# A change to a kernel

A Trainium2 kernel in Tile. Each change is traced through the code before it is run; then its result is given, and at the end why.

## The inputs

From the reference program:

~~~python
D_MODEL = 1024
BATCH = 1
SEQ = 512
DEPTH = 2
CHUNK = 64
Q_BLOCK = 128
PLE_DIM = 256
MLA_HEADS = 4
MLA_NOPE = 64
MLA_ROPE = 32
MLA_V = 64
MLA_Q_RANK = 192
MLA_KV_RANK = 128
ROPE_THETA = 10000.0
DIFF_HEADS = 4
DIFF_QK = 64
DIFF_V = 2 * DIFF_QK
SB_HEADS = 4
SB_D = 64
REL_BUCKETS = 32
REL_MAX_DIST = 128
N_EXPERTS = 16
N_GROUPS = 4
EXPERTS_PER_GROUP = N_EXPERTS // N_GROUPS
TOP_K = 2
D_EXPERT = 512
MLA_IN = MLA_Q_RANK + MLA_KV_RANK + MLA_ROPE
DIFF_IN = 2 * DIFF_HEADS * 2 * DIFF_QK + DIFF_HEADS * DIFF_V
SB_IN = 3 * SB_HEADS * SB_D
D_IN = MLA_IN + DIFF_IN + SB_IN
D_MIX = MLA_HEADS * MLA_V + DIFF_HEADS * DIFF_V + SB_HEADS * SB_D
DEEPNORM_ALPHA = (2 * DEPTH) ** 0.25
DEEPNORM_BETA = (8 * DEPTH) ** -0.25
EPS = 1e-5
NEG_INF = -1e30
kernel_name = "hybrid_chunk_causal_mla_diff_stickbreak_moe"
~~~

The reference program's inputs, by name, type and shape:

~~~text
x: float32 [1, 512, 1024]
p: float32 [2, 1, 512, 256]
positions: int32 [1, 512]
w_in: float32 [2, 1024, 2656]
mla_q_norm: float32 [2, 192]
mla_w_uq: float32 [2, 192, 384]
mla_kv_norm: float32 [2, 128]
mla_w_ukv: float32 [2, 128, 512]
diff_lambda_q1: float32 [2, 64]
diff_lambda_k1: float32 [2, 64]
diff_lambda_q2: float32 [2, 64]
diff_lambda_k2: float32 [2, 64]
diff_subln: float32 [2, 128]
rel_bias: float32 [32, 4]
w_o: float32 [2, 1024, 1024]
ln1_g: float32 [2, 1024]
ln1_b: float32 [2, 1024]
router_w: float32 [1024, 16]
router_b: float32 [16]
w_gate: float32 [2, 16, 1024, 512]
w_up: float32 [2, 16, 1024, 512]
w_down: float32 [2, 16, 512, 1024]
ple_proj: float32 [2, 256, 1024]
ple_gate: float32 [2, 1024, 1024]
ln2_g: float32 [2, 1024]
ln2_b: float32 [2, 1024]
~~~

## The kernel

This version passes the check below. Parts that the changes do not touch are left out, as marked.

~~~python
import math
from contextlib import ExitStack
from fractions import Fraction
import concourse.bass as bass
import concourse.tile as tile
from concourse import mybir
from concourse._compat import with_exitstack
F32 = mybir.dt.float32
F32R = mybir.dt.float32r
BF = mybir.dt.bfloat16
I32 = mybir.dt.int32
U32 = mybir.dt.uint32
AF = mybir.ActivationFunctionType
OP = mybir.AluOpType
# ... lines 15 to 17 left out
L, S, D, NT = 2, 512, 1024, 4
NE, DE = 16, 512
ALPHA = (2 * L) ** 0.25
LINE = 640
CAP = 112
# ... lines 23 to 34 left out
def constants():
# ... lines 36 to 51 left out
    for x in range(LINE):
        rel = x - 511
        onehot[[b for t, b in STEPS if t is None or rel >= t][-1], x] = 1.0
# ... lines 55 to 67 left out
def tile_kernel(ctx, tc, A, out):
    nc = tc.nc
    V, SC, PE, G = nc.vector, nc.scalar, nc.tensor, nc.gpsimd
    f32 = lambda ap: ap.bitcast(F32)
    one = ctx.enter_context(tc.tile_pool(name="one", bufs=1))
    w2 = ctx.enter_context(tc.tile_pool(name="w2", bufs=5))
    w4 = ctx.enter_context(tc.tile_pool(name="w4", bufs=4))
    sm = ctx.enter_context(tc.tile_pool(name="sm", bufs=4))
    ps = ctx.enter_context(tc.tile_pool(name="ps", bufs=2, space=bass.MemoryType.PSUM))
    dr = ctx.enter_context(tc.tile_pool(name="dr", bufs=1, space=bass.MemoryType.DRAM))
    FLEX = (10, 13)
    MRING = [(4, 6), (14, 15), (5, 7)]
    TEMP = 11
    LAST = 8
    TPOS = 3
    SLOTS = [i for i in range(15) if i not in (*FLEX, TEMP, LAST)]
    RA = one.tile([128, len(SLOTS), 2048], F32R, name="RA")
    NRAW = 3
    RAW = one.tile([128, NRAW, 2048], F32, name="RAW")
    VB = one.tile([128, 4096], F32, name="VB")
    CT = one.tile([128, C_KEEP], F32, name="CT")
    IDB = one.tile([128, 128], BF, name="IDB")
    STB = one.tile([128, 128], BF, name="STB")
    CHB = one.tile([128, 64], BF, name="CHB")
    IOB = one.tile([128, 128], BF, name="IOB")
    TRB = one.tile([128, 128], BF, name="TRB")
    ONB = one.tile([128, 128], BF, name="ONB")
# ... lines 95 to 100 stand in the diff
    lnp = ctx.enter_context(tc.tile_pool(name="lnp", bufs=1))
    RW = one.tile([128, 8, 32], F32R, name="RW")
    RB = one.tile([128, 16], F32, name="RB")
    ID = CT[:, C_ID:C_ID + 128]
    col = lambda k: CT[:, k:k + 1]
    bias_d = dr.tile([4, 128, 1280], F32, name="bias_d")
    row_d = dr.tile([4, LINE], F32, name="row_d")
    line_d = dr.tile([4, 128, LINE], F32, name="line_d")
    tab_d = dr.tile([3, 16, 512], F32, name="tab_d")
# ... lines 110 to 116 stand in the diff
    def trp():
        return ps.tile([128, 4, 128], F32, tag="tr", name="trp")
    def after(later, earlier, wait=mybir.DependencyClass.NoSync):
        for e in earlier:
            tc.add_manual_dep(later.ins, e.ins.name, mybir.DependencyInfo(wait, mybir.DependencyReason.DATA),
                              reason="order")
    def hint(label):
        E = mybir.EngineType
        tc.mark_branch_hint_location(label, "LikelyTaken", engines=[E.PE, E.DVE, E.Activation, E.Pool, E.SP])
    def R(slot, off, n, k=None):
        ap = (RA[:, SLOTS.index(slot)] if slot in SLOTS else state[f"slot{slot}"])[:, off:off + n]
        return ap.rearrange("p (k n) -> p k n", k=k) if k else ap
    def bc(src, n):
        return bass.AP(tensor=src.tensor, offset=src.offset, ap=[[0, 128], [1, n]])
    def column(src, n):
        return bass.AP(tensor=src.tensor, offset=src.offset, ap=[[1, n], [1, 1]])
    k512 = lambda t: t.rearrange("p (k c) -> p k c", c=512)
    k256 = lambda t: t.rearrange("p (k c) -> p k c", c=256)
    tsl = lambda t: slice(t * 128, (t + 1) * 128)
    def take(name, dtype, tag="LN"):
        state[name] = lnp.tile([128, 2048], dtype, name=name, tag=tag)
    state = {"ring": [0, 1, 2], "hold": [], "first": [], "copies": []}
    take("LN", F32)
    def raw_chunk(pieces, n):
        i = state["ring"].pop(0)
        state["ring"].append(i)
        t = (RAW[:, i] if i < NRAW else state[f"raw{i}"])[:, :n]
        for view, src in pieces:
            d = nc.sync.dma_start(view(t), src)
            state["last_load"] = d
            if state["hold"]:
                after(d, state["hold"], mybir.DependencyClass.Sync)
        return t
    def split(src, hi, lo, scale=None):
        if scale is None:
            return [SC.copy(hi, src), V.tensor_sub(lo, src, f32(hi))]
        return [SC.activation(hi, src, AF.Copy, scale=scale),
                V.scalar_tensor_tensor(lo, src, scale, f32(hi), op0=OP.mult, op1=OP.subtract)]
    def convert(raw, pair, n):
        hi, lo = R(pair[0], 0, n), R(pair[1], 0, n)
        for a in range(0, n, 1024):
            b = min(n, a + 1024)
            after(SC.copy(hi[:, a:b], raw[:, a:b]), state["copies"])
            after(V.tensor_sub(lo[:, a:b], raw[:, a:b], f32(hi[:, a:b])), state["first"])
        return hi, lo
    def chunk512(src, pair):
        hi, lo = convert(raw_chunk([(k512, src)], 2048), pair, 2048)
        return k512(hi), k512(lo)
    def mm3(o, sh, sl, mh, ml, start, stop):
        PE.matmul(o, sh, mh, start=start, stop=False)
        PE.matmul(o, sh, ml, start=False, stop=False)
        return PE.matmul(o, sl, mh, start=False, stop=stop)
    HS = (0, 1, 2, 3)
    def hT(part, k):
        return R(HS[2 * part + k // 4], (k % 4) * 512, 512)
    def rows_to_T(row, t, tags=("tr", "tr")):
        subs, his = [], []
        for g in range(2):
            p = acc(tags[g]).rearrange("p (j n) -> p j n", j=4)
            for j in range(4):
                PE.transpose(p[:, j], row[:, tsl(4 * g + j)], ID)
            hi, lo = [R(HS[2 * i + g], 0, 2048, 4)[:, :, tsl(t)] for i in range(2)]
            done = split(p, hi, lo)
            subs.append(done[1])
            his.append(done[0])
        return subs, his
    def base(t, a=0, b=1024):
        return VB[:, t * 1024 + a:t * 1024 + b]
    VD = VB[:, :2048].rearrange("p (t n) -> p t n", t=4)
    VS = VB[:, 2048:3072].rearrange("p (t n) -> p t n", t=4)
    VM = RAW[:, 2, 1024:].rearrange("p (t n) -> p t n", t=4)
    SC.dma_start(CT, A["consts"][:, :C_KEEP])
    masks = w4.tile([128, C_ALL - C_KEEP], F32, name="masks", tag="w4")
    SC.dma_start(masks, A["consts"][:, C_KEEP:])
    pos = A["positions"]
    place = lambda t: base((t + 2) % NT)
    loads = []
    for t in range(NT):
        if t == 1:
            first_raw = raw_chunk([(k256, A["w_in"][0].rearrange("(k p) c -> p k c", p=128)[:, :, 2400:2656])], 2048)
            loads.append(state["last_load"])
        d = nc.sync.dma_start(place(t), A["x"][0, tsl(t), :])
        after(d, loads[-1:] if t else [])
# ... lines 200 to 210 left out
    W_IN = [A["w_in"][l].rearrange("(k p) c -> p k c", p=128) for l in range(L)]
    def first_chunks(l):
        raw = first_raw if l == 0 else raw_chunk([(k256, W_IN[l][:, :, 2400:2656])], 2048)
        hi, lo = convert(raw, (5, 7), 2048)
        return k256(hi), k256(lo)
    def value_chunks(l):
        return [chunk512(W_IN[l][:, 4 * i:4 * i + 4, 1376:1888], ((4, 6), (5, 7))[i]) for i in range(2)]
    def layer_params(l):
        q = G if l == 0 else nc.sync
# ... lines 220 to 226 left out
        lv = w2.tile([128, 4, 64], F32, name="lv", tag="w2")
# ... lines 228 to 231 left out
        V.tensor_reduce(le, lv[:, 0:4:2], axis=AX.X, op=OP.add)
        return gq, le
    first = first_chunks(0)
    MAGIC = 1.5 * 2.0 ** 23
    def nearest(o, x, unit):
        V.tensor_scalar(o, x, MAGIC * unit, None, op0=OP.add)
        V.tensor_scalar(o, o, -MAGIC * unit, None, op0=OP.add)
    def axpy(o, x, s, y):
        V.scalar_tensor_tensor(o, x, s, y, op0=OP.mult, op1=OP.add)
    def rotary_tables():
        p64 = w2.tile([128, 64], I32, name="p64", tag="w2")
        G.dma_start(p64, bass.AP(tensor=pos.tensor, offset=pos.offset, ap=[[0, 16], [64, 8], [1, 64]]))
        ag = w4.tile([128, 10, 64], F32, name="ag", tag="w4")
        ang, t0, d1, d2, r0, hh, mm_, ll, kk = (ag[:, i] for i in range(9))
        V.tensor_copy(ang, p64)
        V.tensor_scalar(ang, ang, col(K_INV), None, op0=OP.mult)
# ... lines 248 to 260 left out
        V.tensor_scalar(ll, d1, c1[2], None, op0=OP.mult)
# ... lines 262 to 276 left out
        SC.activation(cos_t, cos_t, AF.Sin, scale=-1.0, bias=halfpi)
        V.tensor_scalar(neg_t, sin_t, -1.0, None, op0=OP.mult)
        for i, t in enumerate((cos_t, neg_t, sin_t)):
            G.dma_start(tab_d[i].rearrange("f (c n) -> (f c) n", c=8), t)
    def router_weights():
        rwr = w2.tile([128, 8, 16], F32, name="rwr", tag="w2")
        G.dma_start(rwr, A["router_w"].rearrange("(k p) e -> p k e", p=128))
        split(rwr, RW[:, :, :16], RW[:, :, 16:])
        G.dma_start(RB, bc(A["router_b"], 16))
    def bias_lines():
        relb = sm.tile([32, 4], F32, name="relb", bufs=1)
        G.dma_start(relb, A["rel_bias"])
        oneh = w4.tile([32, LINE], F32, name="oneh", tag="w4")
        G.dma_start(oneh, A["onehot"])
        ln = w4.tile([4, LINE], F32, name="ln", tag="w4")
        for a, b in ((0, 512), (512, LINE)):
            p = acc()
            PE.matmul(p[:4, :b - a], relb, oneh[:, a:b], start=True, stop=True)
# ... lines 295 to 299 left out
    def position_flag():
        prow = w2.tile([1, 512], I32, name="prow", tag="w2")
        G.dma_start(prow, bass.AP(tensor=pos.tensor, offset=pos.offset, ap=[[512, 1], [1, 512]]))
        it = w2.tile([1, 512], I32, name="it", tag="w2")
        G.iota(it, pattern=[[-1, 512]], base=0, channel_multiplier=0)
        after(V.tensor_tensor(it, it, prow, op=OP.add), state["first"])
        V.tensor_tensor(it, it, prow[:, 0:1].to_broadcast([1, 512]), op=OP.bitwise_xor)
        df = w2.tile([1, 512], F32, name="df", tag="w2")
        V.tensor_scalar(df, it, 0.0, None, op0=OP.not_equal)
        mxd = sm.tile([1, 1], F32, name="mxd", bufs=1)
        V.tensor_reduce(mxd, df, axis=AX.X, op=OP.max)
# ... lines 311 to 313 left out
    def relative_bias(flag):
        for qb in range(4):
            n = 128 * (qb + 1)
            G.dma_start(bias_d[:, :, B_AT[qb]:B_AT[qb] + n].rearrange("h p n -> p h n"),
# ... lines 318 to 320 left out
        with tc.If(odd > 0):
            kf = state["LN"][:, :1024].rearrange("p (a n) -> p a n", a=2)
            rel = state["LN"][:, 1024:].rearrange("p (a n) -> p a n", a=2)
            made = w4.tile([128, 2, 512], F32, name="made", tag="w4")
            sums = [w4.tile([128, 2, 512], F32, name="sums4", tag="w4") for _ in range(2)]
# ... lines 326 to 339 left out
            for qb in range(4):
# ... lines 341 to 344 left out
                G.memset(made[:, 0, :n], 1.0)
                for i, (_, b) in enumerate(STEPS):
                    here, beyond = made[:, i % 2, :n], made[:, 1 - i % 2, :n]
                    if i + 1 < len(STEPS):
                        G.tensor_scalar(beyond, rel[:, 0, :n], float(STEPS[i + 1][0]), None, op0=OP.is_ge)
                        G.tensor_tensor(here, here, beyond, op=OP.subtract)
# ... lines 351 to 357 left out
    for l in range(L):
# ... lines 359 to 379 left out
        ring = [(4, 6), (5, 7)]
        def turn(ring=ring):
            ring.append(ring.pop(0))
            return ring[-1]
        def in_chunk(ranges, pair=None):
# ... lines 385 to 390 left out
            hi, lo = convert(raw_chunk(pieces, 8 * n), pair or turn(), 8 * n)
# ... lines 392 to 397 left out
        def proj_qk(q0, k0, qslot, kslot, ko, pair=None):
# ... lines 399 to 423 left out
        def to_PT(P, n, eng):
# ... lines 425 to 428 left out
            src = p.rearrange("p a b -> p (a b)")[:, :n]
# ... lines 430 to 434 left out
        def attend_sb(j, heads):
            av = acc("av")
# ... lines 437 to 456 left out
        def attend_diff(h, heads, pending=None):
# ... lines 458 to 461 left out
            if h % 2 == 0:
                LN = state["LN"]
                nc.sync.dma_start(LN[:, :1280], bias_d[h])
                bias = [LN[:, B_AT[qb]:B_AT[qb] + 128 * qb + 128] for qb in range(4)]
            else:
                bt = w2.tile([128, 512], F32, name="bt", tag="w2")
                LN = state["LN"]
# ... lines 469 to 495 left out
            on = w2.tile([128, 4, 128], F32, name="on", tag="w2")
# ... lines 497 to 518 left out
        def project_mla():
# ... lines 520 to 522 left out
            split(pa1, cq[0][0], cq[0][1], gq[:, 0:1])
            sq = w4.tile([128, 2, 512], F32, name="sq", tag="w4")
# ... lines 525 to 527 left out
            split(pa2, cq[1][0], cq[1][1], gq[:, 1:2])
            SC.activation(sq[:64, 1], pa2[:64], AF.Square)
            ROPE = RAW[:, 2, :1024].rearrange("p (a n) -> p a n", a=2)
# ... lines 531 to 534 left out
            kr = w4.tile([128, 2, 512], F32, name="kr", tag="w4")
# ... lines 536 to 539 left out
            split(kr[64:96, 0], MQK[0][2][64:96], MQK[0][3][64:96])
            for h in range(1, 4):
                G.dma_start(R(h, 1024, 1024)[64:96], R(0, 1024, 1024)[64:96])
            ckg = w2.tile([128, 512], F32, name="ckg", tag="w2")
            SC.activation(ckg, pb, AF.Copy, scale=gq[:, 2:3])
            sqk = w2.tile([128, 512], F32, name="sqk", tag="w2")
            SC.activation(sqk, pb, AF.Square)
            return ROPE, (sq, sqk, ckg)
        def latent_norm(sq, sqk, ckg):
            stp = acc("s")
            for t in range(NT):
                PE.matmul(stp[:, 4 + t:5 + t], sqk[:, tsl(t)], ONF[:, :1], start=True, stop=True)
            for t in range(NT):
                PE.matmul(stp[:, t:t + 1], sq[:, 0, tsl(t)], ONF[:, :1], start=True, stop=False)
                PE.matmul(stp[:, t:t + 1], sq[:64, 1, tsl(t)], ONF[:64, :1], start=False, stop=True)
            nv = sm.tile([128, 8], F32, name="nv", bufs=1)
            V.tensor_scalar(nv[:, :4], stp[:, :4], 1.0 / 192, EPS, op0=OP.mult, op1=OP.add)
            V.tensor_scalar(nv[:, 4:], stp[:, 4:8], 1.0 / 128, EPS, op0=OP.mult, op1=OP.add)
            nr = sm.tile([128, 8], F32, name="nr", bufs=1)
            G.tensor_tensor(nr, nv, HALF, op=OP.pow)
            V.tensor_scalar(rsq[:, 0], nr[:, :4], 96 ** -0.5, None, op0=OP.mult)
            V.tensor_scalar(rsq[:, 1], nr[:, :4], -(96 ** -0.5), None, op0=OP.mult)
            dg = w2.tile([128, 4, 128], F32, name="dg", tag="w2")
            for t in range(NT):
                V.tensor_scalar(dg[:, t], ID, nr[:, 4 + t:5 + t], None, op0=OP.mult)
            prb = acc("s")
            PE.matmul(prb, ONF, dg.rearrange("p t n -> p (t n)"), start=True, stop=True)
            V.tensor_tensor(ckg, ckg, prb, op=OP.mult)
            split(ckg, ck[0], ck[1])
        def up_mla(ROPE):
            uq, ukv = A["mla_w_uq"][l], A["mla_w_ukv"][l]
            raw = raw_chunk([(lambda t: t[:, 0:384], uq[0:128]), (lambda t: t[:64, 384:768], uq[128:192]),
                             (lambda t: t[64:, 384:768], uq[0:64]), (lambda t: t[:, 768:1280], ukv)], 1280)
            UN, UR, UKV = [], [], []
            for s_ in turn():
# ... lines 575 to 578 left out
            rq = raw[:, :768].rearrange("p (k h n) -> p k h n", k=2, h=4)
            for kt in range(2):
                split(rq[:, kt, :, 64:96], UR[0][:, kt], UR[1][:, kt])
                split(rq[:, kt, :, 0:64], UN[0][:, kt], UN[1][:, kt])
            rk = raw[:, 768:].rearrange("p (h s n) -> p s h n", s=2, h=4)
            for i in range(2):
                split(rk[:, i], UKV[0][:, i], UKV[1][:, i])
            p = acc()
            for kt in range(2):
                mm3(p, m2(UR[0][:, kt]), m2(UR[1][:, kt]), cq[kt][0], cq[kt][1], kt == 0, kt == 1)
            qs = RAW[:, 2, 1024:].rearrange("p (a n) -> p a n", a=2)
# ... lines 590 to 593 left out
            split(qs[:, 0], qr_hl[0], qr_hl[1])
            for h in range(4):
                G.dma_start(R(h, 0, 1024)[64:96], R(10, 1024, 1024)[32 * h:32 * h + 32])
            return UN, UKV
        def up_rest(UN, UKV):
            for j in range(2):
                p = acc()
# ... lines 601 to 603 left out
                for o in range(2):
                    split(p[64 * o:64 * o + 64], MQK[2 * j + o][0][:64], MQK[2 * j + o][1][:64])
            for j in range(2):
                p = acc()
                mm3(p, m2(UKV[0][:, 0, 2 * j:2 * j + 2]), m2(UKV[1][:, 0, 2 * j:2 * j + 2]), ck[0], ck[1], True, True)
                for o in range(2):
                    split(p[64 * o:64 * o + 64], MQK[2 * j + o][2][:64], MQK[2 * j + o][3][:64])
            for t in range(NT):
                p = acc()
                mm3(p[:, :256], ck[0][:, tsl(t)], ck[1][:, tsl(t)], m2(UKV[0][:, 1]), m2(UKV[1][:, 1]), True, True)
                SC.copy(VM[:, t], p[:, :256])
        def attend_mla(qb):
            n = 128 * (qb + 1)
            av = acc("av").rearrange("p (j n) -> p j n", j=4)
            for j in range(2):
                pts = []
                for o in range(2):
                    h = 2 * j + o
                    s = scores(*MQK[h], qb, rows=96)
                    PE.matmul(s[:, n - 64:n], IDB, CHB, start=False, stop=True)
# ... lines 624 to 627 left out
                    P = w2.tile([128, 512], F32, name="P", tag="w2")
                    z = sm.tile([128, 1], F32, name="z")
                    exps.append(SC.activation(P[:, :n], s[:, :n], AF.Exp, bias=nb, scale=rsq[:, 0, qb:qb + 1],
# ... lines 631 to 635 left out
                for kb in range(qb + 1):
                    for o in range(2):
                        PE.matmul(av[64 * o:64 * o + 64, j], VM[:, kb, (2 * j + o) * 64:(2 * j + o + 1) * 64],
                                  pts[o][:, tsl(kb)], start=kb == 0, stop=kb == qb)
            for j in range(2):
                split(av[:, j], MIX[j][0][:, tsl(qb)], MIX[j][1][:, tsl(qb)])
# ... lines 642 to 647 left out
        def zero_sums():
            if l > 0:
                return
            zero = w4.tile([128, 1024], F32, name="zero", tag="w4")
            G.memset(zero, 0.0)
            for i in range(L):
                for t in range(NT):
                    nc.sync.dma_start(y_d[i][tsl(t), :], zero)
# ... lines 656 to 663 left out
        state["copies"] = []
# ... lines 665 to 671 left out
        state["hold"], state["first"] = [], []
        lam = SC.activation(le, le, AF.Exp)
        after(lam, sig)
        V.scalar_tensor_tensor(nlam, le[:, 1:2], -lam_init, le[:, 0:1], op0=OP.add, op1=OP.subtract)
# ... lines 676 to 685 left out
        def w_o_chunk(ks, half, pair):
            pieces = [(lambda v, i=i: k512(v)[:, i:i + 2], w_o[:, ks[i]:ks[i] + 2, half * 512:(half + 1) * 512])
                      for i in (0, 2)]
            hi, lo = convert(raw_chunk(pieces, 2048), pair, 2048)
            return {k: (k512(hi)[:, i], k512(lo)[:, i]) for i, k in enumerate(ks)}
        def project_o(WO, half, t, ks, scale, total=None):
            p = acc()
            for k in ks:
                mm3(p, MIX[k][0][:, tsl(t)], MIX[k][1][:, tsl(t)], WO[k][0], WO[k][1], k == ks[0], k == ks[-1])
            b = base(t, 512 * half, 512 * half + 512)
            if total is None:
                V.scalar_tensor_tensor(b, b, scale, p, op0=OP.mult, op1=OP.add)
            else:
                V.tensor_tensor_reduce(b, p, b, scale=scale, scalar=0.0, op0=OP.add, op1=OP.add, accum_out=total)
# ... lines 700 to 702 left out
        todo = [(half, t) for half in range(2) for t in (3, 2, 0, 1)]
        def next_weights():
            WO.append(w_o_chunk(EARLY, len(WO), wop[len(WO)]))
        for c in ORDER:
            if c == "m":
                ROPE, stats = project_mla()
                wop.append(ring[-1])
                finish()
            elif c == "r":
                ups = up_mla(ROPE)
                latent_norm(*stats)
                wop.append(ring[-1])
            elif c == "u":
                up_rest(*ups)
            elif c == "E":
                next_weights()
                for t in (3, 2):
                    nc.sync.dma_start(base(t), h_src[tsl(t), :])
                for i in range(2):
                    half, t = todo.pop(0)
                    project_o(WO[half], half, t, EARLY, ALPHA)
            else:
                finish = attend_diff(int(c), dq[int(c)], finish if c == "2" else None)
        nc.sync.dma_start(state["LN"][:, :1024], bc(A["ln1_g"][l], 1024))
        nc.sync.dma_start(state["LN"][:, 1024:], bc(A["ln1_b"][l], 1024))
        next_weights()
        for t in (0, 1):
            nc.sync.dma_start(base(t), h_src[tsl(t), :])
# ... lines 731 to 735 left out
        for half, t in todo:
            project_o(WO[half], half, t, EARLY, ALPHA)
        WO = [w_o_chunk(LATE, half, ((4, 6), (10, 13))[half]) for half in range(2)]
        mring = MRING[:]
        prow_ = w4.tile([128, 4, 256], F32, name="prow_", tag="w4")
        nc.sync.dma_start(prow_, A["p"][l, 0].rearrange("(t p) d -> p t d", p=128))
        pT = [[R(12, 512 * (2 * i + kd), 512) for kd in range(2)] for i in range(2)]
        for kd in range(2):
            p = trp()
            for t in range(NT):
                PE.transpose(p[:, t], prow_[:, t, tsl(kd)], ID)
            split(p.rearrange("p a b -> p (a b)"), pT[0][kd], pT[1][kd], 0.5)
        wg = A["ple_gate"][l].rearrange("(k p) c -> p k c", p=128)
        wp = A["ple_proj"][l].rearrange("(k p) c -> p k c", p=128)
        def proj_weights(q):
            pr_ = w2.tile([128, 512], F32, name="pr_", tag="w2")
            nc.sync.dma_start(k256(pr_), wp[:, :, q * 256:(q + 1) * 256])
            pj = w4.tile([128, 2, 512], F32R, name="pj", tag="w4")
            split(pr_, pj[:, 0], pj[:, 1])
            return [k256(pj[:, i]) for i in range(2)]
# ... lines 756 to 761 stand in the diff
                mm3(p[:, :256], hT(0, k)[:, tsl(t)], hT(1, k)[:, tsl(t)], g0[0][:, k], g0[1][:, k], k == 0, k == 7)
            for kd in range(2):
                mm3(p[:, 256:], pT[0][kd][:, tsl(t)], pT[1][kd][:, tsl(t)], pj[0][:, kd], pj[1][:, kd],
                    kd == 0, kd == 1)
            th = w2.tile([128, 512], F32, name="th", tag="w2")
            SC.activation(th[:, :256], p[:, :256], AF.Tanh, scale=0.5)
            prod = V.scalar_tensor_tensor(th[:, :256], th[:, :256], 1.0, p[:, 256:], op0=OP.add, op1=OP.mult)
# ... lines 769 to 774 stand in the diff
        def first_norm(t):
            row = base(t)
            sums = sm.tile([128, 3], F32, name="sums")
            for half in range(2):
                project_o(WO[half], half, t, LATE, 1.0, sums[:, half:half + 1])
            nm = sm.tile([128, 1], F32, name="nm")
            V.tensor_scalar(nm, sums[:, 0:1], sums[:, 1:2], -1.0 / 1024, op0=OP.add, op1=OP.mult)
            sq = RAW[:, 2, :1024]
            squares[t] = SC.activation(sq, row, AF.Square, bias=nm, accum_out=sums[:, 2:3])
            z = w4.tile([128, 1024], F32, name="z", tag="w4")
            V.scalar_tensor_tensor(z, row, nm, LN[:, :1024], op0=OP.add, op1=OP.mult)
            ve = sm.tile([128, 1], F32, name="ve")
            V.tensor_scalar(ve, sums[:, 2:3], 1.0 / 1024, EPS, op0=OP.mult, op1=OP.add)
            rs = sm.tile([128, 1], F32, name="rs")
            pows[t] = G.tensor_tensor(rs, ve, HALF[:, 0:1], op=OP.pow)
            for i in range(2):
                c = slice(512 * i, 512 * i + 512)
                V.scalar_tensor_tensor(row[:, c], z[:, c], rs, LN[:, 1024 + c.start:1024 + c.stop],
                                       op0=OP.mult, op1=OP.add)
            nc.sync.dma_start(h1_d[l][tsl(t), :], row)
        def logits(t):
            for k in range(8):
                PE.matmul(plg[:, t, :32], hT(0, k)[:, tsl(t)], RW[:, k], start=k == 0, stop=False)
                PE.matmul(plg[:, t, :16], hT(1, k)[:, tsl(t)], RW[:, k, :16], start=False, stop=k == 7)
        plg = None
        for c in MLA_REST.split():
# ... lines 801 to 803 left out
            elif c[0] == "n":
                first_norm(t)
            elif c[0] == "t":
                subs, his = rows_to_T(base(t), t, tags=("tr", "av"))
            elif c[0] == "l":
                if plg is None:
                    plg = acc("av").rearrange("p (t e) -> p t e", t=4)
                logits(t)
        for e in exps:
            after(e, [lam])
        state["ring"] = [0, 1, 2]
        ew0 = gate_weights(0, (5, 7)), proj_weights(0)
# ... lines 816 to 821 left out
        SC.activation(sco, sco, AF.Exp, scale=-1.0)
        V.tensor_scalar(sco, sco, 1.0, None, op0=OP.add)
        V.reciprocal(sco, sco)
        sel = T4("sel")
        V.tensor_tensor(sel, sco, RB[:, None, :].to_broadcast([128, 4, 16]), op=OP.add)
        g4 = lambda ap: ap.rearrange("p t (g e) -> p (t g) e", g=4)
        pr = w2.tile([128, 16, 6], F32, name="pr6", tag="w2")
        e4 = g4(sel)
        V.tensor_tensor(pr[:, :, 0:3], e4[:, :, 0:3], e4[:, :, 1:4], op=OP.add)
        V.tensor_tensor(pr[:, :, 3:5], e4[:, :, 0:2], e4[:, :, 2:4], op=OP.add)
        V.tensor_tensor(pr[:, :, 5:6], e4[:, :, 0:1], e4[:, :, 3:4], op=OP.add)
# ... lines 833 to 835 left out
        V.tensor_reduce(fm, grs, axis=AX.X, op=OP.max)
# ... lines 837 to 840 left out
        V.tensor_reduce(fm, key, axis=AX.X, op=OP.max)
# ... lines 842 to 849 left out
        for t in range(NT):
            V.max(top[:, t], msk[:, t])
        for t in range(NT):
# ... lines 853 to 860 left out
        V.tensor_tensor(mb, oh[:, 0], oh[:, 1], op=OP.add)
        prk = acc("av")
        rkv = prk[:, :64].rearrange("p (t e) -> p t e", t=4)
        for t in range(NT):
            PE.matmul(rkv[:, t], TRB, mb[:, t], start=True, stop=t == 0)
            for u in range(t):
                PE.matmul(rkv[:, t], ONB, mb[:, u], start=False, stop=u == t - 1)
        for t in range(NT):
            PE.matmul(prk[:, 64:80], ONB, mb[:, t], start=t == 0, stop=t == 3)
# ... lines 870 to 876 left out
        V.tensor_reduce(rank, c8(tmp), axis=AX.X, op=OP.add)
        def slot_tables(j, name):
            pv = acc("av")
            ohs = w2.tile([128, 8, 128], BF, name="ohs", tag="w2")
            for i in range(8):
                made = V.tensor_scalar(ohs[:, i], IOB, float(CAP + 128 * (j - 1) if j else 0), rank[:, i:i + 1],
                                       op0=OP.add, op1=OP.is_equal)
                for m in range(2):
                    PE.matmul(pv[:, :16], ohs[:, i], c8(B)[:, i, 16 * m:16 * m + 16], start=i + m == 0, stop=i + m == 8)
            ti = sm.tile([128, 16], I32, name=f"ti{name}", bufs=1)
            V.tensor_scalar(ti, pv[:, :16], 1024.0, None, op0=OP.add)
            if j == 0:
                gate_parts(made)
            for i in range(8):
                PE.matmul(pv[:, 32:80], ohs[:, i], c8(B)[:, i, 32:], start=i == 0, stop=i == 7)
            vv = sm.tile([128, 48], F32, name="vv", bufs=1)
            SC.copy(vv, pv[:, 32:80])
            gs = sm.tile([128, 16], F32, name=f"gs{name}", bufs=1)
            V.tensor_add(gs, vv[:, :16], vv[:, 16:32])
            V.tensor_add(gs, gs, vv[:, 32:])
            return ti, gs, made
        def gate_parts(made):
            after(V.tensor_tensor(tmp, oh, sco[:, None].to_broadcast([128, 2, 4, 16]), op=OP.mult), [made])
            gate = sm.tile([128, 2, 4], F32, name="gate", bufs=1)
            g8 = gate.rearrange("p c t -> p (c t)")
            V.tensor_reduce(g8, c8(tmp), axis=AX.X, op=OP.add)
            den = sm.tile([128, 4], F32, name="den", bufs=1)
            V.tensor_add(den, gate[:, 0], gate[:, 1])
            V.reciprocal(den, den)
            V.tensor_tensor(gate, gate, den[:, None].to_broadcast([128, 2, 4]), op=OP.mult)
            for i in range(3):
                gb = sm.tile([128, 8], BF, name="gb", bufs=2)
                V.tensor_copy(gb, g8)
                if i < 2:
                    V.tensor_sub(g8, g8, gb)
# ... lines 912 to 919 stand in the diff
        V.tensor_copy(cmi, cmx)
        def gather(dst, idx):
            G.indirect_dma_start(out=dst, out_offset=None, in_=h1_d[l],
                                 in_offset=bass.IndirectOffsetOnAxis(ap=idx.bitcast(U32), axis=0),
                                 bounds_check=S - 1, oob_is_err=False)
        def scatter(src, idx, dst):
            G.indirect_dma_start(out=dst, out_offset=bass.IndirectOffsetOnAxis(ap=idx.bitcast(U32), axis=0),
                                 in_=src, in_offset=None, bounds_check=S - 1, oob_is_err=False, compute_op=OP.add)
# ... lines 928 to 937 stand in the diff
                for jj in range(4):
# ... lines 939 to 956 stand in the diff
                    if between and k == BETWEEN:
                        between([made])
            return p
        def overflow():
            most = nc.values_load(cmi[0:1, 0:1], min_val=0, max_val=S)
            with tc.If(most > CAP, label=f"over{l}"):
                for j in range(1, 5):
# ... lines 964 to 974 stand in the diff
                        for i in range(2):
                            ix = sm.tile([128, 1], I32, name=f"ix{i}")
                            nc.sync.dma_start(ix, ov_d[l][i, j, bass.ds(e, 1), :].rearrange("e s -> s e"))
                            idx.append(ix)
                        xg = w4.tile([128, 1024], F32, name="xg", tag="w4")
                        G.memset(xg, 0.0)
                        gather(xg, idx[0])
                        xt = w4.tile([128, 8, 128], F32, name="xt", tag="w4")
                        for g in range(2):
                            p = trp()
                            for jj in range(4):
                                PE.transpose(p[:, jj], xg[:, tsl(4 * g + jj)], ID)
                            SC.copy(xt[:, 4 * g:4 * g + 4], p)
                        pgu = []
                        for w in (wgt, wup):
                            p = acc("s")
                            for i in range(2):
                                nc.sync.dma_start(
                                    W, w[bass.ds(e, 1), :, 4 * i:4 * i + 4].rearrange("e p k c -> (e p) k c"))
                                for k in range(4):
                                    PE.matmul(p, xt[:, 4 * i + k], W[:, k], start=i + k == 0, stop=i + k == 4)
                            pgu.append(p)
                        sg = w2.tile([128, 512], F32, name="sg", tag="w2")
                        SC.activation(sg, pgu[0], AF.Silu)
                        V.tensor_tensor(sg, sg, pgu[1], op=OP.mult)
                        p = trp()
                        for kd in range(4):
                            PE.transpose(p[:, kd], sg[:, tsl(kd)], ID)
                        ht = w2.tile([128, 4, 128], F32, name="ht", tag="w2")
                        SC.copy(ht, p)
                        yt = w4.tile([128, 1024], F32, name="yt", tag="w4")
                        for half in range(2):
                            c = slice(half * 512, half * 512 + 512)
                            nc.sync.dma_start(W, wdn[bass.ds(e, 1), :, :, c].rearrange("e p k c -> (e p) k c"))
                            p = acc("s")
# ... lines 1010 to 1018 stand in the diff
            state["ring"].append(NRAW + i)
# ... lines 1020 to 1032 stand in the diff
            def turn_hidden(earlier):
                for i in range(2):
                    x = w2.tile([128, 512], F32R, name=f"ht{i}", tag="w2")[:, :4 * CAP]
                    turned.append(x.rearrange("p (k n) -> p k n", k=4))
                p = trp()
                for kd in range(4):
                    after(PE.transpose(p[:, kd, :CAP], sg[:, tsl(kd)], ID[:CAP, :CAP]), earlier)
                return split(p[:, :, :CAP], *turned)
            def ln2_weights():
                take("LN", F32)
# ... lines 1043 to 1049 stand in the diff
                    mm3(p, turned[0][:, kd], turned[1][:, kd], hi[:, kd], lo[:, kd], kd == 0, kd == 3)
                return p
# ... lines 1052 to 1073 stand in the diff
                    q = EMBEDS[e]
                    weights = gate_weights(q, turn(mring)), proj_weights(q)
# ... lines 1076 to 1082 stand in the diff
                for half in range(2):
                    p = down(half, acc("s")[:CAP])
# ... lines 1085 to 1091 stand in the diff
        LN = state["LN"]
        chain = {}
        def norm_sums(t):
# ... lines 1095 to 1103 stand in the diff
            chain["m", t] = V.tensor_scalar(nm, sums[:, 0:1], sums[:, 1:2], -1.0 / 1024, op0=OP.add, op1=OP.mult)
            SC.activation(base(t), row, AF.Square, bias=nm, accum_out=sums[:, 2:3])
            return row, sums, nm
        def norm_scale(t, row, sums, nm):
            chain["z", t] = V.scalar_tensor_tensor(row, row, nm, LN[:, :1024], op0=OP.add, op1=OP.mult)
            ve = sm.tile([128, 1], F32, name="ve")
            chain["v", t] = V.tensor_scalar(ve, sums[:, 2:3], 1.0 / 1024, EPS, op0=OP.mult, op1=OP.add)
            rs = sm.tile([128, 1], F32, name="rs")
            chain["p", t] = G.tensor_tensor(rs, ve, HALF[:, 0:1], op=OP.pow)
            return rs
        def norm_out(t, row, rs):
            if t in ON_POOL:
                for i in range(2):
                    c = slice(512 * i, 512 * i + 512)
                    SC.activation(row[:, c], row[:, c], AF.Copy, scale=rs)
                    G.tensor_tensor(row[:, c], row[:, c], LN[:, 1024 + c.start:1024 + c.stop], op=OP.add)
            else:
                chain["f", t] = V.scalar_tensor_tensor(row, row, rs, LN[:, 1024:], op0=OP.mult, op1=OP.add)
            if l + 1 < L:
                nc.sync.dma_start(h2_d[l][tsl(t), :], row)
                rows_to_T(row, t)
            else:
# ... lines 1126 to 1135 stand in the diff
                norm_out(t - 1, *at[t - 1])
        norm_out(NT - 1, *at[NT - 1])
        order = [("x", 0, 0), ("x", 0, 1), ("m", 0), ("x", 1, 0), ("x", 1, 1), ("m", 1), ("z", 0), ("v", 0),
                 ("x", 2, 0), ("x", 2, 1), ("m", 2), ("z", 1), ("v", 1), ("f", 0), ("x", 3, 0), ("x", 3, 1), ("m", 3),
                 ("z", 2), ("v", 2), ("f", 1), ("z", 3), ("v", 3), ("f", 2), ("f", 3)]
        order = [a for a in order if a in chain]
        for a, b in zip(order, order[1:]):
            after(chain[b], [chain[a]])
        state["first"] = [chain["f", 3]]
        state["hold"] = y_in
_INS = ['x', 'p', 'positions', 'w_in', 'mla_q_norm', 'mla_w_uq', 'mla_kv_norm', 'mla_w_ukv',
        'diff_lambda_q1', 'diff_lambda_k1', 'diff_lambda_q2', 'diff_lambda_k2', 'diff_subln',
        'rel_bias', 'w_o', 'ln1_g', 'ln1_b', 'router_w', 'router_b', 'w_gate', 'w_up', 'w_down',
        'ple_proj', 'ple_gate', 'ln2_g', 'ln2_b']
def kernel(**inputs):
# ... lines 1151 to 1160 left out
    res = nc.dram_tensor("out_0_dram", (1, S, D), F32, kind="ExternalOutput").ap()
# ... lines 1162 to 1165 left out
~~~

## The check

Each version is built for the chip and then run in the instruction-level simulator with its race detector on. The run must end, and the outputs must be finite and agree with the reference within bounds. A version can fail by a data race, a semaphore race, a deadlock, NaN or inf, wrong values, a read of memory that it has not written, or a refusal by the build. The simulator fills memory that was never written with NaN and refuses most reads of bytes that still belong to an earlier tile. Tile gives a tile its slot at its first write; tiles of one tag take their slots in the order in which the code first writes them, while other ready work may be reordered; a deadlock over slots is found when the kernel is built. The race detector takes semaphore waits and drains, with what follows from them, as order. Queue order serves between TensorE's matmuls and transposes, except in the row-tile case below; on another engine it does not order a compute instruction's write after an earlier compute instruction's read, whatever the distance. It also counts as data races, when nothing orders them, two engines on one PSUM bank and 32-partition quadrant, reads included; two matmuls from different row tiles of one tiling mode into one bank and quadrant; and two Pool instructions in which different Q7 cores both read or both write the same 16 partitions, the cores being counted from each operand's start partition. A wait on an engine's compute instruction covers its earlier compute instructions. Most reads of SBUF or PSUM bytes last written under another tensor's name are refused, padding included.

## Change 1, to the kernel above

~~~diff
--- before.py
+++ after.py
@@ -95,6 +95,7 @@
     ONF = one.tile([128, 128], F32, name="ONF")
     MLA_FIRST = (3, 2)
     MLA_REST = "a1 a0 n3 n2 n1 t3 l3 n0 t2 l2 t1 l1 t0 l0"
+    FETCHED = (("u", 0, 0), ("u", 0, 1), ("d", 0, 0))
     LAST_RING = [(14, 12), (5, 7), (0, 2), (1, 3), (4, 6)]
     ON_POOL = (0,)
     HALF = one.tile([128, 8], F32, name="HALF")
@@ -110,7 +111,6 @@
     h1_d = [dr.tile([S, D], F32, name=f"h1_{i}") for i in range(L)]
     h2_d = [dr.tile([S, D], F32, name=f"h2_{i}") for i in range(L)]
     ov_d = [dr.tile([2, 4, NE, 128], I32, name=f"ov_{i}") for i in range(L)]
-    over_d = dr.tile([S, D], F32, name="over_d")
     y_d = [dr.tile([S, D], F32, name=f"y_{i}") for i in range(L)]
     def acc(tag="mm"):
         return ps.tile([128, 512], F32, tag=tag, name=tag)
@@ -756,6 +756,12 @@
         def gate_weights(q, pair):
             src = wg[:, :, q * 256:(q + 1) * 256]
             return [k256(x) for x in convert(raw_chunk([(k256, src)], 2048), pair, 2048)]
+        scaled = set()
+        def scale_columns(q):
+            scaled.add(q)
+            for t in range(NT):
+                b = base(t, 256 * q, 256 * q + 256)
+                SC.activation(b, b, AF.Copy, scale=ALPHA)
         def embed(q, t, g0, pj):
             p = acc("s" if q or t < 2 else "mm")
             for k in range(8):
@@ -769,6 +775,8 @@
             if q == 0 and t >= 2:
                 after(prod, [ohs_made])
             b = base(t, 256 * q, 256 * q + 256)
+            if q in scaled:
+                return V.tensor_tensor(b, b, th[:, :256], op=OP.add)
             V.scalar_tensor_tensor(b, b, ALPHA, th[:, :256], op0=OP.mult, op1=OP.add)
         pows, squares = {}, {}
         LN = state["LN"]
@@ -912,8 +920,6 @@
                 V.tensor_tensor(c8(B)[:, :, 32 + 16 * i:48 + 16 * i], c8(oh),
                                 gb[:, :, None].to_broadcast([128, 8, 16]), op=OP.mult)
         ti, gs, ohs_made = slot_tables(0, "")
-        for t in range(NT):
-            embed(0, t, *ew0)
         cmx = sm.tile([128, 1], F32, name="cmx", bufs=1)
         V.tensor_reduce(cmx, prk[:, 64:80], axis=AX.X, op=OP.max)
         cmi = sm.tile([128, 1], I32, name="cmi", bufs=1)
@@ -928,10 +934,12 @@
         wgt = A["w_gate"][l].rearrange("e (k p) c -> e p k c", p=128)
         wup = A["w_up"][l].rearrange("e (k p) c -> e p k c", p=128)
         wdn = A["w_down"][l].rearrange("e (k p) c -> e p k c", p=128)
-        def load_tokens(e):
+        def fetch_tokens(e):
             xg = w4.tile([128, 1024], F32, name="xg", tag="w4")[:CAP]
             G.memset(xg, 0.0)
             gather(xg, ti[:CAP, e:e + 1])
+            return xg
+        def turn_tokens(e, xg):
             xh, xl = [R(8 + e % 2, o, 8 * CAP, 8) for o in (0, 1024)]
             for g in range(2):
                 p = trp()
@@ -939,18 +947,26 @@
                     PE.transpose(p[:, jj, :CAP], xg[:, tsl(4 * g + jj)], ID[:CAP, :CAP])
                 split(p[:, :, :CAP], xh[:, 4 * g:4 * g + 4], xl[:, 4 * g:4 * g + 4])
             return xh, xl
+        fetched = {}
+        def fetch_chunk(w, e, i):
+            src = wdn[e, :, :, i * 512:(i + 1) * 512] if w == "d" else {"g": wgt, "u": wup}[w][e, :, 4 * i:4 * i + 4]
+            return raw_chunk([(k512, src)], 2048)
         def expert_chunk(w, e, i):
-            src = wdn[e, :, :, i * 512:(i + 1) * 512] if w == "d" else {"g": wgt, "u": wup}[w][e, :, 4 * i:4 * i + 4]
-            return chunk512(src, turn(mring))
-        def first_matmul(w, e, xs, between=None):
+            if (w, e, i) == ("g", 0, 0):
+                state["first"], state["copies"] = [pows[0]], [squares[0]]
+            elif (w, e, i) == ("g", 0, 1):
+                state["first"], state["copies"] = [pows[0]], [his[-1]]
+            elif (w, e, i) == ("u", 0, 1):
+                state["first"] = [ohs_made]
+            raw = fetched.pop((w, e, i), None)
+            hi, lo = convert(fetch_chunk(w, e, i) if raw is None else raw, turn(mring), 2048)
+            if e == 0:
+                state["first"], state["copies"] = [], []
+            return k512(hi), k512(lo)
+        def first_matmul(w, e, xs, between=None, chunks=None):
             p = acc(("mm", "av")[e % 2])[:CAP]
             for i in range(2):
-                if (e, w) == (0, "g"):
-                    state["first"], state["copies"] = [pows[0]], [his[-1] if i else squares[0]]
-                if (e, w, i) == (0, "u", 1):
-                    state["first"] = [ohs_made]
-                hi, lo = expert_chunk(w, e, i)
-                state["first"], state["copies"] = [], []
+                hi, lo = chunks[i] if chunks else expert_chunk(w, e, i)
                 for kk_ in range(4):
                     k = 4 * i + kk_
                     made = mm3(p, xs[0][:, k], xs[1][:, k], hi[:, kk_], lo[:, kk_], k == 0, k == 7)
@@ -964,11 +980,8 @@
                     to, go, _ = slot_tables(j, "o")
                     nc.sync.dma_start(ov_d[l][0, j - 1].rearrange("e s -> s e"), to)
                     nc.sync.dma_start(ov_d[l][1, j - 1].rearrange("e s -> s e"), go.bitcast(I32))
-                zero = w4.tile([128, 1024], F32, name="zero", tag="w4")
-                G.memset(zero, 0.0)
-                for t in range(NT):
-                    nc.sync.dma_start(over_d[tsl(t), :], zero)
-                W = RAW[:, state["ring"][0]].rearrange("p (k c) -> p k c", k=4)
+                i = state["ring"][0]
+                W = (RAW[:, i] if i < NRAW else state[f"raw{i}"]).rearrange("p (k c) -> p k c", k=4)
                 with tc.For_i(0, NE, 1) as e:
                     for j in range(4):
                         idx = []
@@ -1010,9 +1023,7 @@
                             for kd in range(4):
                                 PE.matmul(p, ht[:, kd], W[:, kd], start=kd == 0, stop=kd == 3)
                             V.tensor_scalar(yt[:, c], p, idx[1].bitcast(F32), None, op0=OP.mult)
-                        scatter(yt, idx[0], over_d)
-                for t in range(NT):
-                    G.dma_start(base(t), over_d[tsl(t), :], accum_op=OP.add)
+                        scatter(yt, idx[0], y_d[l])
         take("slot15", F32R)
         for i, slot in enumerate(FLEX):
             take(f"raw{NRAW + i}", F32, str(slot))
@@ -1020,13 +1031,21 @@
         take(f"raw{NRAW + len(FLEX)}", F32, str(TEMP))
         state["ring"].insert(TPOS, NRAW + len(FLEX))
         BETWEEN = 3
-        EMBEDS = {2: 1, 6: 2, 10: 3}
-        xs = load_tokens(0)
-        pg = first_matmul("g", 0, xs)
+        more = False
+        EMBEDS = {2: 1, 6: 2} if more else {2: 1, 6: 2, 10: 3}
+        chunks = [expert_chunk("g", 0, i) for i in range(2)]
+        xg = fetch_tokens(0)
+        for c in FETCHED:
+            fetched[c] = fetch_chunk(*c)
+        for t in range(NT):
+            embed(0, t, *ew0)
+        overflow()
+        xs = turn_tokens(0, xg)
+        pg = first_matmul("g", 0, xs, chunks=chunks)
         for e in range(NE):
             sg = w2.tile([128, 512], F32, name="sg", tag="w2")[:CAP]
             SC.activation(sg, pg, AF.Silu)
-            xn = load_tokens(e + 1) if e + 1 < NE else None
+            xn = turn_tokens(e + 1, fetch_tokens(e + 1)) if e + 1 < NE else None
             pu = first_matmul("u", e, xs)
             V.tensor_tensor(sg, sg, pu, op=OP.mult)
             turned = []
@@ -1043,7 +1062,6 @@
                 for i, nme in enumerate(("ln2_g", "ln2_b")):
                     d = nc.sync.dma_start(state["LN"][:, 1024 * i:1024 * i + 1024], bc(A[nme][l], 1024))
                     after(d, [state["last_load"]])
-                    after(d, [y_in[2]], mybir.DependencyClass.Sync)
             def down(half, p):
                 hi, lo = expert_chunk("d", e, half)
                 for kd in range(4):
@@ -1052,22 +1070,26 @@
             def weigh(p, half):
                 SC.activation(yt[:, half * 512:(half + 1) * 512], p, AF.Copy, scale=gs[:CAP, e:e + 1])
             if e + 1 == NE:
-                take("last", F32, str(LAST))
-                pick, yt = state["last"][:, :512], state["last"][:CAP, 512:1536]
+                y_in = [G.dma_start(base(t), y_d[l][tsl(t), :], accum_op=OP.add) for t in range(NT)]
+                take("last", F32R, str(LAST))
+                pick = w2.tile([128, 512], F32R, name="pick", tag="w2")
+                yh, yl = state["last"][:CAP, :1024], state["last"][:CAP, 1024:]
                 for t in range(NT):
                     V.tensor_scalar(pick[:, tsl(t)], CT[:, C_IOTA:C_IOTA + 128], float(128 * t), tok,
                                     op0=OP.add, op1=OP.is_equal)
+                if more:
+                    ew3 = gate_weights(3, turn(mring)), proj_weights(3)
+                    embed(3, 0, *ew3)
                 cut = turn_hidden([])
                 for half in range(2):
+                    c = slice(512 * half, 512 * half + 512)
                     p = down(half, acc("mm")[:CAP])
-                    state["first"], state["copies"] = cut[1:], cut[:1]
-                    weigh(p, half)
+                    split(p, yh[:, c], yl[:, c], gs[:CAP, e:e + 1])
+                state["first"], state["copies"] = cut[1:], cut[:1]
                 state["ring"] = [i for i in state["ring"] if i < NRAW]
-                if l + 1 < L:
+                if l == 0:
                     first = first_chunks(l + 1)
                 state["first"], state["copies"] = [], []
-                overflow()
-                y_in = [G.dma_start(base(t), y_d[l][tsl(t), :], accum_op=OP.add) for t in range(NT)]
                 ln2_weights()
             else:
                 if e in EMBEDS:
@@ -1076,7 +1098,16 @@
                     for t in range(NT):
                         embed(q, t, *weights)
                 if e == max(EMBEDS):
-                    mring[:] = LAST_RING
+                    if more:
+                        scale_columns(3)
+                    else:
+                        mring[:] = LAST_RING
+                if more and e + 3 == NE:
+                    i, slot = NRAW, FLEX[0]
+                    state["ring"].remove(i)
+                    take(f"slot{slot}", F32R, str(slot))
+                    at_ = [15 in pair for pair in mring].index(True)
+                    mring[at_] = (14, slot)
                 pg = first_matmul("g", e + 1, xn, turn_hidden)
                 xs = xn
                 yt = w4.tile([128, 1024], F32, name="yt", tag="w4")[:CAP]
@@ -1085,7 +1116,7 @@
                     weigh(p, half)
                 scatter(yt, ti[:CAP, e:e + 1], y_d[l])
             if e == NE - 2:
-                if l + 1 < L:
+                if l == 0:
                     params = layer_params(l + 1)
                 tok = sm.tile([128, 1], F32, name="tok", bufs=1)
                 V.tensor_copy(tok, ti[:, NE - 1:])
@@ -1095,9 +1126,10 @@
             row = w4.tile([128, 1024], F32, name="row", tag="w4")
             sums = sm.tile([128, 3], F32, name="sums")
             for i in range(2):
-                p = acc(("s", "av")[i])
+                p = acc("av")
                 c = slice(512 * i, 512 * i + 512)
-                PE.matmul(p, pick[:CAP, tsl(t)], yt[:, c], start=True, stop=True)
+                PE.matmul(p, pick[:CAP, tsl(t)], yh[:, c], start=True, stop=False)
+                PE.matmul(p, pick[:CAP, tsl(t)], yl[:, c], start=False, stop=True)
                 chain["x", t, i] = V.tensor_tensor_reduce(row[:, c], p, base(t)[:, c], scale=1.0, scalar=0.0,
                                                           op0=OP.add, op1=OP.add, accum_out=sums[:, i:i + 1])
             nm = sm.tile([128, 1], F32, name="nm")
@@ -1126,10 +1158,14 @@
                 nc.sync.dma_start(out[0, tsl(t), :], row)
         at = {}
         for t in range(2):
+            if more and t:
+                embed(3, t, *ew3)
             at[t] = norm_sums(t)
         for t in range(NT):
             rs = norm_scale(t, *at[t])
             if t + 2 < NT:
+                if more:
+                    embed(3, t + 2, *ew3)
                 at[t + 2] = norm_sums(t + 2)
             at[t] = at[t][0], rs
             if t:
~~~

### Trace

1. Hunks, in order.
- `FETCHED`: three early chunks; DRAM `over_d` removed.
- `scaled`, `scale_columns`, a branch in `embed`: run only under `more`.
- `embed(0, ...)` moves later; `load_tokens` splits into `fetch_tokens` (tag w4) and `turn_tokens`.
- `fetch_chunk`, `expert_chunk`, `first_matmul(chunks=)`: raw ring, `mring`, manual order edges.
- `overflow`: `W` may be a `raw{i}` tile; the scatter goes to `y_d[l]`.
- `overflow()` moves before the expert loop.
- `ln2_weights` loses its wait on `y_in[2]`.
- Last expert: `y_in` first, `last` as F32R, `pick` on w2, `split` instead of `weigh`.
- `more` branches; `l == 0` for `l + 1 < L`.
- `norm_sums`: both halves on tag av, two matmuls.

2. Dead code. `more = False`, so `EMBEDS` stays `{2: 1, 6: 2, 10: 3}`, `scaled` stays empty and `mring[:] = LAST_RING` still fires at e = 10. With L = 2, `l == 0` equals `l + 1 < L`.

3. Raw ring. `state["ring"] = [0, 1, 2]`; `gate_weights(0, (5, 7))` takes 0, giving [1, 2, 0]. Appending 3, 4 and inserting 5 at position 3 gives [1, 2, 0, 5, 3, 4]. Then g00 takes 1, g01 takes 2, u00 takes 0, u01 takes 5, d00 takes 3. The ring is now [4, 1, 2, 0, 5, 3]. Does `W` overwrite a fetched chunk? `i = state["ring"][0]` is 4, the only one of six not just taken. Is a fetched chunk overwritten before conversion? At e = 0 u00 and u01 are converted first. Then g10 loads raw4, g11 loads RAW1, d00 is converted from raw3, d01 loads RAW2. At e = 1 u10 takes 0 and u11 takes 5, and g20 takes 3, after d00 was read. From there each load is converted at once, so no chunk is lost.

4. Converted pairs. `turn(mring)` gives g00 (4, 6) and g01 (14, 15). `ew0` sits in (5, 7). Could the early conversions clobber `ew0` before the delayed `embed(0, ...)`? They avoid (5, 7); the first write there is u00, traced after the embeds and after the `If`. u01 goes to (4, 6) after the g matmuls that read it. Slot 15 is `take("slot15", F32R)` on tag LN, whose earlier tile is last read in `first_norm`, and nothing there waits on g01.

5. `raw4` is first written inside the `If`. Its tag "13" slot was read by `project_o(WO[1], ...)` through pair (10, 13). If the branch is skipped, the first write is the g10 load on `nc.sync`. Is it ordered after those matmuls? The same queue earlier issues `nc.sync.dma_start(h1_d[l][tsl(t), :], row)` for "n0", the last norm. That DMA waits on the VectorE write of `row`, which follows the `tensor_tensor_reduce` that waits on the last `project_o` matmul. The order is therefore made of waits. In the branch, `W` is loaded before `W[:, k]` is read.

6. Slots across the `If`. Tag w4 has 4: `pj` is released by the embeds, the outer `xg` stays live until `turn_tokens(0, xg)`. Inside, `xg`, `xt`, `yt` make four in all, and the inner `xg` is free once its transposes end, before `yt` is written. Tag w2 has 5: `ohs`, then `sg`, `ht`. PSUM: `pg` is not yet taken, `prk` (av) is read by `cmx` before the branch, `pv` takes av, `pgu` holds both s slots until `sg` is formed. The allocations of `B`, `oh`, `tmp`, `rank` are left out. No printed line forms a slot cycle.

7. Manual edges. g00 gets `[pows[0]], [squares[0]]` and g01 gets `[pows[0]], [his[-1]]`, as before, each cleared by `if e == 0`. u01 gets `[ohs_made]`, which now points from after the `If` to before it. Every edge points to an earlier-traced instruction, so these edges alone close no cycle; the `If` runs as one unit between the two ends. At e = 15 `cut` now gates only `first_chunks`, which comes later in trace order.

8. Sums in `y_d`. `zero_sums` zeroes both `y_d[i]`. The overflow scatters add first, then the scatters of e = 0..14. The Trainium skill, "DMA: Bandwidth & Descriptors", warns that an accumulating DMA beside another access of the same bytes loses writes unless the earlier one is waited for. `y_d[l]` is a pool tile, every scatter names it whole as `out`, and Tile tracks that write-after-write with semaphores. The same holds for the reads by `y_in`, traced after the scatter of e = 14. Is `base(t)` scaled by ALPHA before anything is added? Columns 0..255 are scaled before the `If`, the others at e = 2, 6, 10, and `y_in` comes at e = 15. Overflow terms used to be added unscaled after the scaling, and still are. The waits lost with `over_d` guarded only `over_d`, `base` and the removed `zero` tile.

9. `ln2_weights`. The removed edge tied an `LN` load to `y_in[2]`, which touches `base(2)` and `y_d`, not `LN`. The new `LN` tile still waits for the release of `slot15`, unused since `LAST_RING` at e = 10. No data order is lost.

10. Last expert. `last` takes tag "8"; `turn_tokens` uses slot `8 + e % 2`, so slot 8 is last read at e = 14 and e = 15 uses slot 9. `yh`, `yl` cover columns 0..1023 and 1024..2047 on 112 partitions, each written in two halves of 512 by `split` and read on those same 112 partitions. In `split`, ScalarE reads `p` and writes `hi`; VectorE reads `p` and `f32(hi)`, so it waits on ScalarE and the two never share the bank at once. It has one PSUM tensor input, the limit in the Trainium skill, "PSUM — Partial Sum Buffer". All operands start at partition 0. hi + lo equals `p * gs`. Both halves take tag mm, 2 slots, free because `pg` and `pu` at e = 15 are on av.

11. `pick`. Tag w2 then holds `sg`, `pick`, `ht0`, `ht1`: four of five. All 4 × 128 columns and 128 partitions are written before use, and 0 and 1 survive F32R exactly. F32R is a 4-byte output in SBUF written by VectorE, like `lo` in `split`. Empty slots carry `ti` = 1024, which matches no token 0..511.

12. `norm_sums`. Each half opens its own av bank with `start=True` and closes on the `yl` matmul; K = 112, M = 128, N = 512, both operands F32R. With two slots, ("x", 1, 0) needs ("x", 0, 0) done, and so on to ("x", 3, 1). That is the sequence in `order`, so slot reuse and manual edges agree. `rows_to_T` uses tr.

13. Space. w2 tiles stay 2 KiB and `last` stays 8 KiB per partition; nothing grows.

14. Weighing. No step reached a fault. The riskiest new access is `raw4` as `W` inside the moved `If`; `i = state["ring"][0]` selects the free buffer and the `h1_d` store orders it after the slot-13 readers. Next are the shared accumulates into `y_d[l]`, ordered as accesses of one tile. The remaining doubt lies in lines left out, chiefly pool tags of the router tiles. The forecast is a pass.

Verdict before the run: it passes the check (chance of passing: 70 in 100).

### Result

The version deadlocked.

~~~text
DeadlockException: Deadlock detected!
Tile xg_4683 (needed by I-4494, BassTileConditionalBlock from kernel.py::978) is waiting for a slot of tag 'w4' of pool 'w4' (bufs=4); only 1 of that tag's slots is held (by xg_4332), but this control-flow block can't start until as many are free as its body uses.
If the tiles on a line above must be live at the same time, raise bufs= for their tag or give some of them another tag.
  line 1198, in kernel: with tile.TileContext(nc) as tc:
~~~

## Trying a fix

The message says that the conditional block needs free slots of tag w4, of which there are 4, while `xg_4332` holds 1, leaving 3. `xg_4683` is the body's tile. The `j` loop writes `xg`, `xt` and `yt` four times, twelve tiles, so the body likely counts as using all 4 slots. The block starts as one unit and cannot borrow the slot of an outer tile. The change calls `fetch_tokens(0)` before `overflow()`, but its last readers, the transposes in `turn_tokens(0, xg)`, come after it and write tiles of tag tr, which take their slots after the block's own tr tiles: the block waits for a release that waits for the block. A repair can end the outer `xg` before `overflow()`. Turning the tokens first does so and keeps the early gather; `xs` lives in slot 8, outside w4. Fetching later would lose that gather.

~~~diff
--- before.py
+++ after.py
@@ -1040,6 +1040,6 @@
         for t in range(NT):
             embed(0, t, *ew0)
+        xs = turn_tokens(0, xg)
         overflow()
-        xs = turn_tokens(0, xg)
         pg = first_matmul("g", 0, xs, chunks=chunks)
         for e in range(NE):
~~~

All readers of the outer `xg` now precede the block, so w4 can reach 4 free slots and no wait leads back. The two tr tiles of the turn are released by its splits, and the embeds release their s, mm, w2 and w4 tiles. Slot 8 carries `xs` across the block, whose body does not name it. The new risk is a hidden second fault, above all `raw4` first written inside the block or a left-out tile of another tag; a pass remains likelier. Chance of passing: 80 in 100.

The patched version passed the check.

The run confirms that the build finds slots for each tag once the outer `xg` ends before the `If`, and that the values agree; nothing was run on a chip. As one held slot of the four was enough to stop the block, the body counts as using all four; neither the message nor the run shows how that number is reached. The patch cures the fault for the check. It gives up letting the block start before expert 0's gather, transposes and splits are done. Giving the outer `xg` a buffer outside w4 would also free the slot.

## Why change 1 failed

The message itself gives the deciding rule for a tag none of whose slots is held by a tile that the body uses: a control-flow block starts only when as many slots of the tag are free as its body uses. In the kernel before the change, `overflow()` ran after the last expert, when the last `xg` had been transposed and `yt` lived in `state["last"]`, so no printed w4 tile crossed the block.

On a chip. The build stops while the instructions are being ordered, so no program exists and nothing reaches a chip.

The trace in hindsight. Step 6 visited the right place and closed it wrongly: "Inside, `xg`, `xt`, `yt` make four in all, and the inner `xg` is free once its transposes end". It counted peak live tiles for one `j` and assumed that a conditional block takes slots one at a time, as straight-line code does. It noted that "the outer `xg` stays live until `turn_tokens(0, xg)`", yet left out what the unrolled `for j in range(4)` allocates.

A block that runs as one unit, as step 7 says, with one slot pinned by a reader after it, should have left the question open. "No printed line forms a slot cycle" was false, and step 14 ranked `raw4` and `y_d` above this place. The patched version keeps both as they were and passes.

To carry over. When a `tc.If` block is moved, list every pool tile written before it and used after it. For each such tag, the slots that those of these tiles which the body does not use still hold when the block starts, and the slots that the body uses, must together fit in `bufs`. Where it is not known how the build counts the body's slots, a cautious bound is the number of tiles that the unrolled body uses, up to `bufs`; the peak live number may be too low. A count above that bound is a reason to look closer, not proof of a deadlock.
